# A change to a kernel

A Trainium2 kernel in raw Bass. Each change is traced through the code before it is run; then its result is given, and at the end why.

## The inputs

From the reference program:

~~~python
D_MODEL = 1024
BATCH = 1
SEQ = 512
DEPTH = 1
CHUNK = 64
D_MIX = D_MODEL
RET_WIDTH = D_MIX // 2
RET_HEADS = 4
RET_HEAD_DIM = RET_WIDTH // RET_HEADS
POOL_WIDTH = D_MIX - RET_WIDTH
POOL_WINDOWS = (2, 4, 8, 16)
POOL_GROUPS = len(POOL_WINDOWS)
POOL_GROUP_WIDTH = POOL_WIDTH // POOL_GROUPS
D_IN = 4 * RET_WIDTH + POOL_WIDTH
ROPE_BASE = 10000.0
N_EXPERTS = 32
TOP_K = 4
D_FF_EXPERT = D_MODEL
SWIGLU_LIMIT = 7.0
SWIGLU_ALPHA = 1.702
MOE_BLOCK = 128
EPS = 1e-6
kernel_name = "hybrid_retention_pool_moe_block"
_drawn_inputs = setup_inputs
def setup_inputs(seed: int = 0) -> dict:
    key = jax.random.key(seed)
    ks = jax.random.split(key, 16)
    f32 = jnp.float32
    L, E, D, F = DEPTH, N_EXPERTS, D_MODEL, D_FF_EXPERT
    return {
        "x": jax.random.normal(ks[0], (BATCH, SEQ, D), f32),
        "norm_mix_w": 1.0 + 0.02 * jax.random.normal(ks[1], (L, D), f32),
        "w_in": jax.random.normal(ks[2], (L, D, D_IN), f32) * D ** -0.5,
        "ret_norm_w": 1.0 + 0.02 * jax.random.normal(ks[3], (L, RET_WIDTH), f32),
        "w_pool": jax.random.normal(ks[4], (L, POOL_GROUPS, POOL_GROUP_WIDTH, POOL_GROUP_WIDTH), f32) * POOL_GROUP_WIDTH ** -0.5,
        "pool_scale": 1.0 + 0.02 * jax.random.normal(ks[5], (L, POOL_WIDTH), f32),
        "w_out": jax.random.normal(ks[6], (L, D_MIX, D), f32) * D_MIX ** -0.5,
        "norm_ffn_w": 1.0 + 0.02 * jax.random.normal(ks[7], (L, D), f32),
        "w_router": jax.random.normal(ks[8], (L, D, E), f32) * D ** -0.5,
        "b_router": 0.01 * jax.random.normal(ks[9], (L, E), f32),
        "w_gu": jax.random.normal(ks[10], (L, E, D, 2 * F), f32) * D ** -0.5,
        "b_gu": 0.02 * jax.random.normal(ks[11], (L, E, 2 * F), f32),
        "w_down": jax.random.normal(ks[12], (L, E, F, D), f32) * F ** -0.5,
        "b_down": 0.02 * jax.random.normal(ks[13], (L, E, D), f32),
        "norm_final_w": 1.0 + 0.02 * jax.random.normal(ks[14], (D,), f32),
    }
def setup_inputs(seed=0):
    import zlib
    import numpy as np
    out = dict(_drawn_inputs(seed))
    spreads = {}
    factors = {'ret_norm_w': 3.325, 'b_gu': 6.197, 'b_down': 7.044, 'norm_final_w': 2.87}
    for name, (base, spread) in spreads.items():
        noise = np.random.default_rng([zlib.crc32(name.encode()), seed]).standard_normal(out[name].shape)
        drawn = base * np.exp(spread * noise) if base else spread * noise
        out[name] = __import__('jax').numpy.asarray(drawn.astype(out[name].dtype))
    for name, factor in factors.items():
        out[name] = (out[name] * factor).astype(out[name].dtype)
    return out
~~~

## The kernel

This version passes the check below. Parts that the changes do not touch are left out, as marked.

~~~python
from contextlib import ExitStack
import concourse.bass as bass
from concourse import mybir
ALU = mybir.AluOpType
ACT = mybir.ActivationFunctionType
AX_X = mybir.AxisListType.X
F32 = mybir.dt.float32
BF16 = mybir.dt.bfloat16
F16 = mybir.dt.float16
I32 = mybir.dt.int32
U32 = mybir.dt.uint32
P = 128
CAP = 88
EPS = 1e-6
# ... lines 15 to 19 left out
SCALE_X = 16.0
SCALE_W = 32.0
SCALE_A = 64.0
UNSCALE = 1.0 / (SCALE_X * SCALE_W)
def build_program(nc, x, norm_mix_w, w_in, ret_norm_w, w_pool, pool_scale, w_out, norm_ffn_w, w_router,
                  b_router, w_gu, b_gu, w_down, b_down, norm_final_w, rope, decay, small, out):
    _, S, D = x.shape
    E = w_router.shape[2]
    F = w_down.shape[2]
    NT = S // P
    KD = D // P
    W = w_in.shape[2] // 5
    H = W // P
# ... lines 33 to 36 left out
    GU_CH = KD
    DN_CH = F // P // 2
    CH = GU_CH + DN_CH
    RAW = CH // 2
# ... lines 41 to 45 left out
    assert D == F and W == 512 and H == 4 and NT == 4 and GU_CH == 8 and S == 512 and PER * CAP <= 512 and CAP <= P - E
    y_rows = nc.dram_tensor("y_rows", [BLOCKS * FIRST, D], F32, kind="Internal").ap()
    with ExitStack() as ctx:
        def sb(name, shape, dt=F32):
            return ctx.enter_context(nc.sbuf_tensor(name, shape, dt))
        def sem(name):
            return ctx.enter_context(nc.semaphore(name))
        ring = sb("ring", [P, CH, SLOT])
        arena = sb("arena", [P, 24160])
# ... lines 55 to 58 left out
        x_sb = region(NT * D).rearrange("p (t d) -> p t d", t=NT)
        reg_h = region(KD * S)
        reg_vg = region(2048 + 2048 + 2560)
        reg_d = region(2048)
        reg_r = region(2048)
        reg_p = region(2112 + 1056 + 2048)
        hT = reg_h.bitcast(F16).rearrange("p (i k s) -> p i k s", i=2, k=KD)
        mixT = reg_h.rearrange("p (k s) -> p k s", k=KD)
        v_sb = reg_vg[:, 0:2048].rearrange("p (t c) -> p t c", t=NT)
# ... lines 68 to 74 stand in the diff
        rot = reg_r[:, 1024:2048].rearrange("p (b c) -> p b c", b=2)
        PADS = 16
        pT = reg_p[:, 0:2112].rearrange("p (g c) -> p g c", g=H)
        psum_a = reg_p[:, 2112:2112 + 528]
        psum_b = reg_p[:, 2640:2640 + 528]
# ... lines 80 to 82 left out
        bgu_raw = mixtok[:, 0, :]
        parts = reg_vg[:, 0:4096].bitcast(F16).rearrange("p (i t d) -> p i t d", i=2, t=NT)
        nf_row = reg_vg[:, 4096:5120]
        h2T = reg_d.rearrange("p (b k c) -> p b k c", b=2, k=KD)
        xn2 = reg_r.rearrange("p (b c) -> p b c", b=2)
        xT = reg_h[:, 0:KD * CAP].bitcast(F16).rearrange("p (i k c) -> p i k c", i=2, k=KD)
        actT = reg_h[:, 768:768 + KD * CAP].bitcast(F16).rearrange("p (i k c) -> p i k c", i=2, k=KD)
        act32 = reg_d[:, 0:PER * CAP].rearrange("p (b c) -> p b c", b=2)
        yT = reg_h[:, 1536:1536 + KD * CAP].rearrange("p (k c) -> p k c", k=KD)
# ... lines 92 to 99 left out
        def got(t):
            if t == 0:
                return reg_vg[:, 0:4096].rearrange("p (k d) -> p k d", k=TOP_K)
# ... lines 103 to 111 left out
        sm = sb("sm", [P, small.shape[1]])
        ident = sm[:, 0:128]
# ... lines 114 to 117 left out
        ranks = sm[:, 384:384 + RANKS]
        tri = sb("tri", [P, P], BF16)
        ones = sb("ones", [P, P], BF16)
        wp_sb = sb("wp_sb", [P, H, P])
        wr_sb = sb("wr_sb", [P, KD, E])
# ... lines 123 to 129 stand in the diff
        var = sb("var", [P, 16, 4])
        std = sb("std", [P, 16, 4])
        rstd = sb("rstd", [P, 16, 4])
        nwt = sb("nwt", [P, 4])
        logit = sb("logit", [P, NT, E])
        top8 = sb("top8", [P, NT, 8])
        idx8 = sb("idx8", [P, NT, 8], U32)
        idxf = sb("idxf", [P, NT, 8])
        negmax = sb("negmax", [P, NT])
        expo = sb("expo", [P, NT, TOP_K])
        esum = sb("esum", [P, NT])
        einv = sb("einv", [P, NT])
        gates = sb("gates", [P, NT, TOP_K])
        chosen = sb("chosen", [P, NT, E])
        chosen_b = sb("chosen_b", [P, NT, E], BF16)
        rank1 = sb("rank1", [P, E, NT])
        rank_row = sb("rank_row", [P, NT, E])
        passed_b = sb("passed_b", [P, NT, E])
        row_f = sb("row_f", [P, NT * TOP_K])
        row_u = sb("row_u", [P, NT * TOP_K], U32)
        fetch_gates = sb("fetch_gates", [P, NT, TOP_K])
        past_first = sb("past_first", [P, NT])
        count_i = sb("count_i", [P, E], I32)
        count_max = sb("count_max", [P, 1])
        count_max_i = sb("count_max_i", [P, 1], I32)
        ps = ctx.enter_context(nc.psum_tensor("ps", [P, 8, 512], F32))
        wide = [("z", n) for n in range(16)]
# ... lines 157 to 164 stand in the diff
            turned += [("h2", t, 0), ("h2", t, 1), ("log", t, 0), ("log", t, 1)]
        turned += [("h2", 3, 0), ("h2", 3, 1), ("log", 3, 0), ("pos", 0)]
        bank_of, turn_of = {}, {}
        for first, order in ((0, wide), (4, turned)):
            for n, key in enumerate(order):
                bank_of[key], turn_of[key] = first + n % 4, n // 4
        empty = {key for key in turned if key[0] == "log" and key[2] == 1}
        uses = [0] * 8
        for key in wide + turned:
# ... lines 174 to 177 left out
        def bank(key):
            return ps[:, bank_of[key], :]
        def take(pe, key):
            if turn_of[key]:
                pe.wait_ge(bank_free[bank_of[key]], turn_of[key])
        def emptied(eng, key):
            eng.wait_ge(bank_free[bank_of[key]], turn_of[key] + 1)
        def free(ins, key):
# ... lines 186 to 191 stand in the diff
        dec_loaded = sem("dec_loaded")
        norms_loaded = sem("norms_loaded")
        wpool_loaded = sem("wpool_loaded")
        router_loaded = sem("router_loaded")
        bgu_loaded = sem("bgu_loaded")
        rw_loaded = sem("rw_loaded")
        consts_made = sem("consts_made")
        bgu_turned = sem("bgu_turned")
        ss_ready = sem("ss_ready")
        std_ready = sem("std_ready")
        xn_ready = sem("xn_ready")
        x_turned = sem("x_turned")
        hT_ready = sem("hT_ready")
        z_done = sem("z_done")
        win_high = sem("win_high")
# ... lines 207 to 213 stand in the diff
        sig_gate = sem("sig_gate")
        silu_ready = sem("silu_ready")
        gate_ready = sem("gate_ready")
        pad_ready = sem("pad_ready")
        scores_done = sem("scores_done")
# ... lines 219 to 285 left out
        def win(c):
            return ring[:, WIN_RAW[c]:WIN_RAW[c] + 2, :].rearrange("p s c -> p (s c)")
        def win_split(c):
            return ring[:, WIN_SPLIT[c]:WIN_SPLIT[c] + 2, :].bitcast(F16)
        def win_half(a, half):
            return a[..., half * KD * W // 2:(half + 1) * KD * W // 2]
# ... lines 292 to 294 left out
        def load_chunk(sp, c, e):
            dst = ring[:, c % RAW, :]
# ... lines 297 to 299 left out
            src = w_down[0, bass.ds(e, 1), r:r + 2 * P, :].rearrange("a (j p) c -> p (a j) c", p=P)
# ... lines 301 to 328 left out
        MISC = ps[:, 6:8, :]
        GU = ps[:, 0:4, 0:PER * CAP]
        YT = ps[:, 4:6, 0:4 * CAP]
        def pe_gather(pe, i):
            for d in range(KD):
                o = (MISC if i == 0 else YT)[:, d // 4, (d % 4) * CAP:(d % 4 + 1) * CAP]
                for t in range(NT):
                    mm = pe.matmul(o, parts[:, i, t, d * P:(d + 1) * P], onehot[:, t, :],
                                   start=(t == 0), stop=(t == NT - 1), skip_group_check=True)
            return mm
        def product(pe, o, w, col, src, k, start, stop):
            for n, (i, j) in enumerate(((0, 0), (0, 1), (1, 0))):
                mm = pe.matmul(o, w[:, i, col:col + P], src[:, j, k, :], start=start and n == 0,
# ... lines 342 to 345 left out
        def pe_gu(pe, k, b):
            for j in range(PER):
                f = gu_tile(b, j)
                mm = product(pe, GU[:, b, j * CAP:(j + 1) * CAP], split_of(k), f * P, xT, k,
                             k == 0 and j == 0, k == KD - 1)
            return mm
        def pe_down(pe, f):
            for d in range(KD):
                mm = product(pe, YT[:, d // 4, (d % 4) * CAP:(d % 4 + 1) * CAP], split_of(GU_CH + f // 2),
                             (f % 2) * D + d * P, actT, f, f == 0 and d % 4 == 0, f == KD - 1)
            return mm
        def pe_turn_rows(pe):
            for d in range(KD):
                mm = pe.transpose(MISC[0:CAP, d // 4, (d % 4) * P:(d % 4 + 1) * P], yT[:, d, :], ident)
# ... lines 360 to 365 left out
        def act_xT(act, i):
            src = (MISC if i == 0 else YT)[:, :, 0:4 * CAP]
# ... lines 368 to 384 left out
        def act_ah(act, b):
            return act.activation(actT[:, 0, 2 * b:2 * b + 2, :].rearrange("p j c -> p (j c)"), act32[:, b % 2], ACT.Copy)
        def dve_al(dve, b):
            return dve.tensor_tensor(actT[:, 1, 2 * b:2 * b + 2, :].rearrange("p j c -> p (j c)"), act32[:, b % 2],
                                     actT[:, 0, 2 * b:2 * b + 2, :].rearrange("p j c -> p (j c)"), ALU.subtract)
        def act_sig(act, b):
            return act.activation(sig[:, b % 2], gub[:, b % 2, 0], ACT.Sigmoid, scale=ALPHA)
        def act_yT(act, half):
            return act.activation(yT[:, 4 * half:4 * half + 4, :].rearrange("p k c -> p (k c)"),
                                  YT[:, half, :], ACT.Copy, scale=1.0 / (SCALE_A * SCALE_W))
        def act_row(act, half, rows=y_row):
            return act.activation(rows[0:CAP, half * 512:(half + 1) * 512], MISC[0:CAP, half, :], ACT.Copy)
        def store_rows(act, row):
            return act.dma_start(y_rows[bass.ds(row, CAP), :], y_row[0:CAP, :])
        def further_blocks(eng, block, skip_block, setup=None):
            most = eng.value_load(count_max_i[0:1, 0:1], min_val=0, max_val=S)
            with eng.If(most > CAP):
                if setup:
                    setup()
                with eng.Fori(0, E) as e:
                    c = eng.value_load(count_i[0:1, bass.ds(e, 1)], min_val=0, max_val=S)
                    with eng.Fori(1, BLOCKS) as b:
                        with eng.If(c > b * CAP):
                            block(e, b, e * (BLOCKS - 1) + b)
                            eng.sem_inc(passed, 1)
# ... lines 410 to 413 left out
                eng.nop()
            with eng.Else():
                eng.nop()
            eng.nop()
            return most
# ... lines 419 to 427 stand in the diff
                elif c == 4:
                    sp.wait_ge(win_low, 3)
                    sp.wait_ge(win_pool_low, 1)
                sp.dma_start(win(c).rearrange("p (k c) -> p k c", k=KD), src).then_inc(win_loaded[c], 16)
                if c == 1:
                    sp.dma_start(reg_r[:, 0:1024], rope).then_inc(rope_loaded, 16)
                    sp.dma_start(reg_d, decay).then_inc(dec_loaded, 16)
                    sp.dma_start(rw_sb[:, :], ret_norm_w[0:1, :].to_broadcast([P, W])).then_inc(rw_loaded, 16)
                    sp.dma_start(wp_sb[:, :, :], w_pool[0].rearrange("g c d -> c g d")).then_inc(wpool_loaded, 16)
                    sp.dma_start(wr_sb[:, :, :], w_router[0].rearrange("(k p) e -> p k e", p=P)).then_inc(router_loaded, 16)
                    sp.dma_start(br_sb[:, :], b_router[0:1, :].to_broadcast([P, E])).then_inc(router_loaded, 16)
# ... lines 439 to 441 left out
            sp.wait_ge(win_low, 5)
            sp.dma_start(ring[:, 4:6, :].rearrange("p s (a c) -> p (s a) c", a=2),
                         w_out[0, W:2 * W, :].rearrange("(k p) c -> p k c", p=P)).then_inc(wout_loaded[1], 16)
            sp.wait_ge(z_done, 12)
            sp.dma_start(ring[:, 6:8, :].rearrange("p s (a c) -> p (s a) c", a=2),
                         w_out[0, 0:W, :].rearrange("(k p) c -> p k c", p=P)).then_inc(wout_loaded[0], 16)
            sp.wait_ge(win_low, 9)
            expert0((2, 3))
            sp.wait_ge(z_done, 20)
# ... lines 451 to 466 left out
            def one(e, b, n):
# ... lines 468 to 472 left out
            def skip():
                for s in range(RAW):
                    sp.sem_inc(more_loaded[s], 32)
            def clear():
                sp.wait_ge(zeros_ready, 1)
                sp.dma_start(y_rows[FIRST:BLOCKS * FIRST, :].rearrange("(n p) d -> p n d", p=P),
                             zeros.unsqueeze(1).to_broadcast([P, (BLOCKS - 1) * FIRST // P, D])).then_inc(cleared, 16)
# ... lines 480 to 486 left out
        def _(pool):
            pool.memset(ones[:, :], 1.0).then_inc(consts_made, 1)
            pool.memset(pT[:, :, 0:PADS], 0.0).then_inc(pad_ready, 1)
            pool.wait_ge(win_high, 4)
            pool.tensor_tensor(win_half(win_split(1)[:, 1], 1), win_half(win(1), 1), win_half(win_split(1)[:, 0], 1),
                               ALU.subtract).then_inc(win_pool_low, 1)
            pool.wait_ge(rw_loaded, 16)
            for t in range(NT):
                pool.wait_ge(silu_ready, t + 1)
                pool.tensor_tensor(gate_sb[:, t, :], gate_sb[:, t, :], rw_sb[:, :], ALU.mult).then_inc(gate_ready, 1)
            step = 0
            pool.wait_ge(pad_ready, 1)
            for n, g in enumerate(reversed(range(H))):
                emptied(pool, ("z", 16 + n))
                src = pT[:, g, :]
# ... lines 502 to 504 left out
                while w < WINDOWS[g]:
                    dst = psum_a if src is not psum_a else psum_b
                    pool.tensor_tensor(dst[:, w:PADS + S], src[:, w:PADS + S], src[:, 0:PADS + S - w], ALU.add)\
                        .then_inc(pool_step, 1)
                    pool.memset(dst[:, 0:w], 0.0).then_inc(pool_step, 1)
                    step += 2
                    pool.wait_ge(pool_step, step)
                    src = dst
                    w *= 2
                pool.tensor_tensor(src[:, PADS:2 * PADS], src[:, PADS:2 * PADS], corr[:, g, :], ALU.mult)\
# ... lines 515 to 541 left out
                            .then_inc(got_rows[n], 16)
            with pool.If(most > CAP):
                pool.wait_ge(cleared, 32)
                fetch(y_rows)
            with pool.Else():
                fetch(y_rows[0:FIRST - CAP, :])
# ... lines 548 to 558 stand in the diff
                norms[0] += 1
                act.wait_ge(ss_ready, r + 1)
                act.activation(std[:, r, 0:width], ss[:, r, 0:width], ACT.Sqrt, bias=eps_t[:, :], scale=1.0 / n)\
                    .then_inc(std_ready, 1)
            def first_norm(t):
                act.wait_ge(x_loaded[t], 16)
                if t >= 2:
                    act.wait_ge(x_turned, t - 1)
# ... lines 567 to 582 stand in the diff
                        act.wait_ge(win_scaled, 1)
                        act.activation(win_half(win_split(c)[:, 0], half), win_half(win(c), half), ACT.Copy)\
                            .then_inc(win_high, 1)
# ... lines 586 to 602 stand in the diff
                ins = act.activation(dst, bank(("qk", n)).rearrange("p (h c) -> p h c", h=H), ACT.Copy)
                free(ins, ("qk", n))
            def gate_sig(t):
                act.wait_ge(z_done, 8 + t + 1)
                act.activation(gate_sb[:, t, :], bank(("z", 8 + t)), ACT.Sigmoid, scale=UNSCALE).then_inc(sig_gate, 1)
            qk(0)
            qk(1)
            high_win(2)
            for n in range(2, 6):
                qk(n)
            high_win(3)
            gate_sig(0)
            qk(6)
            gate_sig(1)
            qk(7)
            gate_sig(2)
            gate_sig(3)
            high_win(4)
            for t in range(NT):
                act.wait_ge(z_done, 12 + t + 1)
                ins = act.activation(v_sb[:, t, :], bank(("z", 12 + t)), ACT.Copy, scale=UNSCALE)
                free(ins, ("z", 12 + t))
            for h in range(H):
                act.wait_ge(pv_done, h + 1)
                for j in range(NT):
                    ins = act.activation(mixtok[:, h, j * P:(j + 1) * P], bank(("pv", h))[:, j * P:(j + 1) * P],
                                         ACT.Square, accum_out=ss[:, 4 + h, j:j + 1])
                ins.then_inc(ss_ready, 1)
                root(NT, P)
                if h == H - 1:
                    act.dma_start(nf_row, norm_ffn_w[0:1, :].to_broadcast([P, D])).then_inc(nf_loaded, 16)
                act.wait_ge(z_done, 16 + h + 1)
                act.wait_ge(pad_ready, 1)
                ins = act.activation(pT[:, H - 1 - h, PADS:PADS + S], bank(("z", 16 + h)), ACT.Copy, scale=UNSCALE)
                free(ins, ("z", 16 + h))
            for h in range(H):
                act.wait_ge(mix_turned, h + 1)
# ... lines 640 to 646 stand in the diff
                free(ins, ("pool", n))
            def norm2(t):
                act.wait_ge(x2_ready, t + 1)
                if t >= 2:
                    act.wait_ge(h2_turned, t - 1)
                    act.wait_ge(parts_ready, t - 1)
                act.activation(xn2[:, t % 2], x_sb[:, t, :], ACT.Square, accum_out=ss[:, 8 + t, 0:1])\
                    .then_inc(ss_ready, 1)
                root(1, D)
            def high_part(t):
                act.wait_ge(xn2_ready, t + 1)
                act.activation(parts[:, 0, t, :], xn2[:, t % 2], ACT.Copy, scale=SCALE_X).then_inc(hi_ready, 1)
            def turned_h2(t):
# ... lines 660 to 662 left out
                for i in range(2):
                    ins = act.activation(h2T[:, t % 2, 4 * i:4 * i + 4, :].rearrange("p k c -> p (k c)"),
                                         bank(("h2", t, i)), ACT.Copy)
                    free(ins, ("h2", t, i))
# ... lines 667 to 676 left out
            def first_high(c):
                act.wait_ge(slot_loaded[c], 16)
                act.wait_ge(*((z_done, 20), (scores_done, 16), (out_done, 8))[c // 2])
# ... lines 680 to 703 left out
            act.dma_start(fin_w, norm_final_w.rearrange("(a d) -> a d", a=1).to_broadcast([P, D])).then_inc(tail_loaded, 16)
# ... lines 705 to 754 left out
            act.activation(wgT, ps[:, 0, :], ACT.Copy).then_inc(wgT_ready, 1)
# ... lines 756 to 763 left out
            def one(e, b, n):
# ... lines 765 to 784 left out
                act.wait_ge(more["turned"], n)
# ... lines 786 to 791 left out
            def skip():
                act.sem_inc(more["high"], CH)
                act.sem_inc(more["sig"], GB)
                act.sem_inc(more["ah"], GB)
                for k in ("xT", "yT", "row"):
                    act.sem_inc(more[k], 2)
                act.sem_inc(more["stored"], 16)
            further_blocks(act, one, skip, last_stored)
            for t in range(NT):
                act.wait_ge(acc_ready, 2 * t + 2)
                act.activation(o_row[:, t, :], x_sb[:, t, :], ACT.Square, accum_out=ss[:, 12 + t, 0:1])\
                    .then_inc(ss_ready, 1)
                root(1, D)
# ... lines 805 to 814 stand in the diff
                    if k % 4 == 0:
                        take(pe, ("x", t, k // 4))
                    mm = pe.transpose(bank(("x", t, k // 4))[:, (k % 4) * P:(k % 4 + 1) * P],
                                      xn1[:, t % 2, k * P:(k + 1) * P], ident)
                mm.then_inc(x_turned, 1)
            def z(n):
                c = min(n // 4, 4)
# ... lines 822 to 831 stand in the diff
                        else:
                            col = k * W + (H - 1 - (n - 16)) * P
# ... lines 834 to 840 stand in the diff
                for h in range(H):
                    mm = pe.transpose(bank(("qk", n))[:, h * P:(h + 1) * P], rot[:, n % 2, h * P:(h + 1) * P], ident)
                mm.then_inc(qk_turned, 1)
            def scores(h):
                for i in range(NT):
                    take(pe, ("s", h, i))
                    emptied(pe, ("qk", 7))
                    emptied(pe, ("qk", 6))
                    pe.matmul(bank(("s", h, i))[:, 0:S - i * P], kT[:, h, i * P:(i + 1) * P], qT[:, h, i * P:S],
                              start=True, stop=True).then_inc(scores_done, 1)
            def pv(h):
                pe.wait_ge(sT_ready, NT * (h + 1))
                for t in range(NT):
                    emptied(pe, ("z", 12 + t))
                take(pe, ("pv", h))
                for j in range(NT):
                    for i in range(j + 1):
                        off = 4 * i - i * (i - 1) // 2
                        mm = pe.matmul(bank(("pv", h))[:, j * P:(j + 1) * P],
                                       sT[:, h % 2, (off + j - i) * P:(off + j - i + 1) * P],
                                       v_sb[:, i, h * P:(h + 1) * P], start=(i == 0), stop=(i == j))
# ... lines 862 to 873 stand in the diff
            turn_qk(7)
            z(10)
            pe.wait_ge(dec_loaded, 16)
            scores(0)
            z(11)
# ... lines 879 to 886 left out
            for h in range(H):
                pe.wait_ge(mixtok_ready, h + 1)
                take(pe, ("mix", h))
                for j in range(NT):
                    mm = pe.transpose(bank(("mix", h))[:, j * P:(j + 1) * P], mixtok[:, h, j * P:(j + 1) * P], ident)
                mm.then_inc(mix_turned, 1)
            pe.wait_ge(wpool_loaded, 16)
            for n, g in enumerate(reversed(range(H))):
                pe.wait_ge(pooled_ready, n + 1)
                take(pe, ("pool", n))
                pe.matmul(bank(("pool", n)), wp_sb[:, g, :], pT[:, g, PADS:PADS + S], start=True, stop=True)\
                    .then_inc(pool_done, 1)
            for h in range(H):
                emptied(pe, ("mix", h))
            for c in range(2):
                pe.wait_ge(wout_loaded[c], 16)
            def project(m):
                t, half = m // 2, m % 2
                take(pe, ("out", m))
                for k in range(KD):
                    if m == 0 and k == H:
                        for n in range(H):
                            emptied(pe, ("pool", n))
                    mm = pe.matmul(bank(("out", m)), mixT[:, k, t * P:(t + 1) * P],
                                   wout(k)[:, half * 512:(half + 1) * 512], start=(k == 0), stop=(k == KD - 1))
                mm.then_inc(out_done, 1)
            def turn_h2(t):
                pe.wait_ge(xn2_ready, t + 1)
                for k in range(KD):
                    if k % 4 == 0:
                        take(pe, ("h2", t, k // 4))
                    mm = pe.transpose(bank(("h2", t, k // 4))[:, (k % 4) * P:(k % 4 + 1) * P],
                                      xn2[:, t % 2, k * P:(k + 1) * P], ident)
                mm.then_inc(h2_turned, 1)
            def route(t):
                emptied(pe, ("h2", t, 0))
                emptied(pe, ("h2", t, 1))
                pe.wait_ge(router_loaded, 32)
                take(pe, ("log", t, 0))
                for k in range(KD):
                    mm = pe.matmul(bank(("log", t, 0))[:, 0:E], h2T[:, t % 2, k, :], wr_sb[:, k, :],
                                   start=(k == 0), stop=(k == KD - 1))
                mm.then_inc(logits_done, 1)
            for t in range(NT):
                project(2 * t)
                if t >= 1:
                    turn_h2(t - 1)
                project(2 * t + 1)
                if t >= 1:
                    route(t - 1)
# ... lines 937 to 943 stand in the diff
                for i in range(min(t + 1, NT)):
                    mm = pe.matmul(pos[:, t * E:(t + 1) * E], (tri if i == t else ones)[:, :], chosen_b[:, i, :],
                                   start=(i == 0), stop=(i == min(t, NT - 1)))
            mm.then_inc(pos_done, 1)
            def gather(e, i):
# ... lines 949 to 958 left out
            def expert(e, first=False, last=False):
# ... lines 960 to 962 left out
                for k in range(KD):
                    split_done(pe, e, k)
                    for b in range(GB):
                        mm = pe_gu(pe, k, b)
                        if k == KD - 1:
                            mm.then_inc(gu_done, 1)
                    if k < KD - 1:
                        mm.then_inc(chunk_used, 1)
# ... lines 971 to 977 left out
                for f in range(KD):
# ... lines 979 to 983 left out
                    mm = pe_down(pe, f)
                    if f % 2 == 1 and f < KD - 1:
                        mm.then_inc(chunk_used, 1)
                    elif f == KD - 1:
                        mm.then_inc(y_done, 1)
# ... lines 989 to 994 left out
            for t in range(NT):
                mm = pe.transpose(ps[:, 0, t * P:(t + 1) * P], wg[:, t, :], ident)
            mm.then_inc(wg_turned, 1)
# ... lines 998 to 1003 left out
            def one(e, b, n):
# ... lines 1005 to 1008 left out
                for k in range(KD):
                    pe.wait_ge(more["low"], CH * (n - 1) + k + 1)
                    for i in range(GB):
                        mm = pe_gu(pe, k, i)
                    mm.then_inc(more["used"], 1)
                for f in range(KD):
# ... lines 1015 to 1017 left out
                    mm = pe_down(pe, f)
                    if f % 2 == 1:
                        mm.then_inc(more["used"], 1)
                pe.wait_ge(more["yT"], 2 * n)
                pe_turn_rows(pe).then_inc(more["turned"], 1)
                pe.wait_ge(more["stored"], 16 * n)
            def skip():
                pe.sem_inc(more["gathered"], 2)
                pe.sem_inc(more["used"], CH)
                pe.sem_inc(more["turned"], 1)
            further_blocks(pe, one, skip, last_stored)
# ... lines 1029 to 1036 left out
        def _(dve):
            steps = [0]
            def step(ins):
                ins.then_inc(dve_step, 1)
                steps[0] += 1
                dve.wait_ge(dve_step, steps[0])
            def inverse_root(r, width, n):
                dve.wait_ge(ss_ready, r + 1)
                v, y, w = var[:, r, 0:width], rstd[:, r, 0:width], nwt[:, 0:width]
                step(dve.tensor_scalar(v, ss[:, r, 0:width], 1.0 / n, EPS, ALU.mult, ALU.add))
                dve.wait_ge(std_ready, r + 1)
                step(dve.reciprocal(y, std[:, r, 0:width]))
# ... lines 1049 to 1102 stand in the diff
                if n >= 2:
                    dve.wait_ge(qk_turned, n - 1)
                    dve.wait_ge(rot_ready, n - 1)
                zz = bank(("z", n)).rearrange("p (h c) -> p h c", h=H)
                dst = rot[:, n % 2].rearrange("p (h c) -> p h c", h=H)
                tmp = sT[:, n % 2, 0:512].rearrange("p (h c) -> p h c", h=H)
                cb = rope_c[:, t, :].unsqueeze(1).to_broadcast([P, H, P])
                sb_ = rope_s[:, t, :].unsqueeze(1).to_broadcast([P, H, P])
                dve.tensor_tensor(dst, zz, cb, ALU.mult)
                dve.tensor_tensor(tmp[:, :, 0:64], zz[:, :, 64:128], sb_[:, :, 0:64], ALU.mult)
                ins = dve.tensor_tensor(tmp[:, :, 64:128], zz[:, :, 0:64], sb_[:, :, 64:128], ALU.mult)
                free(ins, ("z", n))
                emptied(dve, ("z", n))
                dve.tensor_tensor(dst, dst, tmp, ALU.add).then_inc(rot_ready, 1)
            def silu(t):
                dve.wait_ge(sig_gate, t + 1)
                ins = dve.scalar_tensor_tensor(gate_sb[:, t, :], bank(("z", 8 + t)), UNSCALE, gate_sb[:, t, :],
                                               ALU.mult, ALU.mult)
                free(ins, ("z", 8 + t))
                emptied(dve, ("z", 8 + t))
                dve.sem_inc(silu_ready, 1)
            def decayed(h):
# ... lines 1125 to 1127 left out
                for i in range(NT):
                    n = S - i * P
                    dve.wait_ge(scores_done, NT * h + i + 1)
                    ins = dve.tensor_tensor(sT[:, h % 2, off:off + n], bank(("s", h, i))[:, 0:n], dec[:, h, 0:n], ALU.mult)
                    free(ins, ("s", h, i))
                    off += n
                emptied(dve, ("s", h, 3))
                dve.sem_inc(sT_ready, NT)
            def head_norm(h):
                inverse_root(4 + h, NT, P)
                dve.wait_ge(gate_ready, NT)
                for j in range(NT):
                    ins = dve.scalar_tensor_tensor(
                        mixtok[:, h, j * P:(j + 1) * P], bank(("pv", h))[:, j * P:(j + 1) * P], rstd[:, 4 + h, j:j + 1],
                        gate_sb[:, j, h * P:(h + 1) * P], ALU.mult, ALU.mult)
                free(ins, ("pv", h))
                emptied(dve, ("pv", h))
                dve.sem_inc(mixtok_ready, 1)
# ... lines 1146 to 1151 stand in the diff
            dve.wait_ge(rot_ready, 8)
            low_win(3, 0)
            silu(0)
            low_win(3, 1)
            silu(1)
# ... lines 1157 to 1160 left out
            low_win(4, 0)
            low_win(4, 1)
            def pooled(n):
# ... lines 1164 to 1166 left out
                dve.scalar_tensor_tensor(pT[:, g, PADS:PADS + S], s[:, PADS:PADS + S], 1.0 / WINDOWS[g],
                                         pT[:, g, PADS:PADS + S], ALU.mult, ALU.subtract).then_inc(pooled_ready, 1)
# ... lines 1169 to 1178 left out
            def residual(t):
                for half in range(2):
                    m = 2 * t + half
                    dve.wait_ge(out_done, m + 1)
                    xs = x_sb[:, t, half * 512:(half + 1) * 512]
                    ins = dve.tensor_tensor(xs, bank(("out", m)), xs, ALU.add)
# ... lines 1185 to 1187 left out
                dve.sem_inc(x2_ready, 1)
            def normed(t):
# ... lines 1190 to 1192 left out
                dve.scalar_tensor_tensor(xn2[:, t % 2], x_sb[:, t, :], rstd[:, 8 + t, 0:1], nf_row,
                                         ALU.mult, ALU.mult).then_inc(xn2_ready, 1)
            def low_part(t):
                dve.wait_ge(hi_ready, t + 1)
                dve.scalar_tensor_tensor(parts[:, 1, t, :], xn2[:, t % 2], SCALE_X, parts[:, 0, t, :],
                                         ALU.mult, ALU.subtract).then_inc(parts_ready, 1)
# ... lines 1199 to 1202 left out
            def choose(t):
# ... lines 1204 to 1206 left out
                ins = dve.tensor_tensor(logit[:, t, :], bank(("log", t, 0))[:, 0:E], br_sb[:, :], ALU.add)
# ... lines 1208 to 1216 left out
                dve.tensor_scalar(negmax[:, t:t + 1], top8[:, t, 0:1], -1.0, None, ALU.mult).then_inc(top_ready, 1)
# ... lines 1218 to 1236 left out
            ins = dve.tensor_copy(count_max_i[:, :], count_max[:, :])
            step(ins)
            ins = dve.tensor_tensor(rank_row[:, :, :], rank1[:, :, :].rearrange("p e t -> p t e"),
# ... lines 1240 to 1242 left out
            dve.sem_inc(counts_ready, 1)
            def rows_and_gates():
# ... lines 1245 to 1268 left out
                dve.sem_inc(routed, 1)
# ... lines 1270 to 1324 left out
            def one(e, b, n):
# ... lines 1326 to 1349 left out
            def skip():
                dve.sem_inc(more["onehot"], 1)
                dve.sem_inc(more["low"], CH)
                dve.sem_inc(more["prod"], 2 * GB)
                for k in ("biased", "glu", "act32", "act"):
                    dve.sem_inc(more[k], GB)
            further_blocks(dve, one, skip, last_stored)
            dve.wait_ge(tail_loaded, 32)
            def add_row(t, k):
                dve.wait_ge(got_rows[t * TOP_K + k], 16)
                ins = dve.scalar_tensor_tensor(x_sb[:, t, :], got(t)[:, k, :], fetch_gates[:, t, k:k + 1],
# ... lines 1361 to 1367 left out
            def finish(t):
                inverse_root(12 + t, 1, D)
                dve.scalar_tensor_tensor(o_row[:, t, :], x_sb[:, t, :], rstd[:, 12 + t, 0:1], fin_w,
                                         ALU.mult, ALU.mult).then_inc(out_ready, 1)
# ... lines 1372 to 1386 left out
    half = P // 2
# ... lines 1388 to 1430 left out
~~~

## The check

Each version is built for the chip and then run in the instruction-level simulator with its race detector on. The run must end, and the outputs must be finite and agree with the reference within bounds. A version can fail by a data race, a semaphore race, a deadlock, NaN or inf, wrong values, a read of memory that it has not written, or a refusal by the build. The simulator fills memory that was never written with NaN and refuses most reads of bytes that still belong to an earlier tile. The race detector takes semaphore waits and drains, with what follows from them, as order. Queue order serves between TensorE's matmuls and transposes, except in the row-tile case below; on another engine it does not order a compute instruction's write after an earlier compute instruction's read, whatever the distance. It also counts as data races, when nothing orders them, two engines on one PSUM bank and 32-partition quadrant, reads included; two matmuls from different row tiles of one tiling mode into one bank and quadrant; and two Pool instructions in which different Q7 cores both read or both write the same 16 partitions, the cores being counted from each operand's start partition. A wait on an engine's compute instruction covers its earlier compute instructions. Most reads of SBUF or PSUM bytes last written under another tensor's name are refused, padding included.

## Change 1, to the kernel above

~~~diff
--- before.py
+++ after.py
@@ -68,7 +68,7 @@
         gate_sb = reg_vg[:, 2048:4096].rearrange("p (t c) -> p t c", t=NT)
         sT = reg_vg[:, 4096:6656].rearrange("p (b c) -> p b c", b=2)
         xn1 = reg_vg[:, 0:2048].rearrange("p (b c) -> p b c", b=2)
-        h32 = reg_vg[:, 2048:4096].rearrange("p (b k c) -> p b k c", b=2, k=KD)
+        nm_row = reg_vg[:, 2048:3072]
         dec = reg_d.rearrange("p (h c) -> p h c", h=H)
         rope_c = reg_r[:, 0:512].rearrange("p (t c) -> p t c", t=NT)
         rope_s = reg_r[:, 512:1024].rearrange("p (t c) -> p t c", t=NT)
@@ -123,7 +123,6 @@
         br_sb = sb("br_sb", [P, E])
         rw_sb = sb("rw_sb", [P, W])
         bguT = sb("bguT", [P, E, NF])
-        nm_w = sb("nm_w", [P, KD])
         ps_w = sb("ps_w", [P, H])
         eps_t = sb("eps_t", [P, 1])
         ss = sb("ss", [P, 16, 4])
@@ -157,8 +156,8 @@
         for h in range(H):
             wide += [("pv", h), ("z", 16 + h)]
         wide += [("pool", g) for g in range(H)] + [("out", m) for m in range(2 * NT)]
-        turned = [("bgu", j) for j in range(4)] + [("x", t, i) for t in range(NT) for i in range(2)]
-        turned += [("qk", n) for n in range(8)]
+        turned = [("x", t, i) for t in range(NT) for i in range(2)]
+        turned += [("qk", n) for n in range(2)] + [("bgu", j) for j in range(4)] + [("qk", n) for n in range(2, 8)]
         turned += [("s", h, i) for h in range(H) for i in range(NT)]
         turned += [("mix", h) for h in range(H)]
         for t in range(NT - 1):
@@ -186,6 +185,7 @@
             ins.then_inc(bank_free[bank_of[key]], 1)
         x_loaded = [sem(f"x_loaded{t}") for t in range(NT)]
         win_loaded = [sem(f"win_loaded{c}") for c in range(5)]
+        win0_loaded = sem("win0_loaded")
         wout_loaded = [sem(f"wout_loaded{c}") for c in range(2)]
         small_loaded = sem("small_loaded")
         rope_loaded = sem("rope_loaded")
@@ -207,7 +207,9 @@
         win_low = sem("win_low")
         win_scaled = sem("win_scaled")
         win_pool_low = sem("win_pool_low")
-        h32_ready = sem("h32_ready")
+        root_table = sem("root_table")
+        nm_loaded = sem("nm_loaded")
+        eps_made = sem("eps_made")
         h_high = sem("h_high")
         rot_ready = sem("rot_ready")
         qk_turned = sem("qk_turned")
@@ -419,9 +421,19 @@
         block = ctx.enter_context(nc.Block())
         @block.sync
         def _(sp):
-            for t in range(NT):
+            def load_x(t):
                 sp.dma_start(x_sb[:, t, :], xt_d[:, t, :]).then_inc(x_loaded[t], 16)
-            for c in range(5):
+            def load_win0(half):
+                src = w_in[0, half * D // 2:(half + 1) * D // 2, 0:W].rearrange("(k p) c -> p k c", p=P)
+                dst = win_half(win(0), half).rearrange("p (k c) -> p k c", k=KD // 2)
+                sp.dma_start(dst, src).then_inc(win_loaded[0] if half else win0_loaded, 16)
+            load_x(0)
+            load_win0(0)
+            load_x(1)
+            load_win0(1)
+            load_x(2)
+            load_x(3)
+            for c in range(1, 5):
                 src = w_in[0, :, win_cols[c] * W:(win_cols[c] + 1) * W].rearrange("(k p) c -> p k c", p=P)
                 if c == 3:
                     sp.wait_ge(win_low, 2)
@@ -548,11 +560,14 @@
             pool.nop()
         @block.scalar
         def _(act):
+            act.dma_start(nm_row, norm_mix_w[0:1, :].to_broadcast([P, D])).then_inc(nm_loaded, 16)
             act.dma_start(sm[:, :], small).then_inc(small_loaded, 16)
-            with nc.allow_non_contiguous_dma(reason="1024 weights, one on each partition and tile"):
-                act.dma_start(nm_w[:, :], norm_mix_w[0].rearrange("(k p) -> p k", p=P)).then_inc(norms_loaded, 16)
+            act.dma_start(bgu_raw[:, :], b_gu[0].rearrange("e (q c) -> (e q) c", q=4)).then_inc(bgu_loaded, 16)
+            with nc.allow_non_contiguous_dma(reason="512 weights, one on each partition and group"):
                 act.dma_start(ps_w[:, :], pool_scale[0].rearrange("(g p) -> p g", p=P)).then_inc(norms_loaded, 16)
-            act.dma_start(bgu_raw[:, :], b_gu[0].rearrange("e (q c) -> (e q) c", q=4)).then_inc(bgu_loaded, 16)
+            act.wait_ge(eps_made, 1)
+            act.activation(std[:, 15, 0:1], eps_t[:, :], ACT.Sqrt).then_inc(root_table, 1)
+            act.wait_ge(root_table, 1)
             norms = [0]
             def root(width, n):
                 r = norms[0]
@@ -567,16 +582,19 @@
                 act.activation(xn1[:, t % 2], x_sb[:, t, :], ACT.Square, accum_out=ss[:, t, 0:1]).then_inc(ss_ready, 1)
                 root(1, D)
             def turned_h(t):
-                act.wait_ge(h32_ready, t + 1)
-                act.activation(hT[:, 0, :, t * P:(t + 1) * P], h32[:, t % 2], ACT.Copy, scale=SCALE_X)\
-                    .then_inc(h_high, 1)
+                act.wait_ge(x_turned, t + 1)
+                for i in range(2):
+                    act.activation(hT[:, 0, 4 * i:4 * i + 4, t * P:(t + 1) * P],
+                                   bank(("x", t, i)).rearrange("p (k c) -> p k c", k=4), ACT.Copy, scale=SCALE_X)\
+                        .then_inc(h_high, 1)
             def high_win(c):
-                act.wait_ge(win_loaded[c], 16)
+                if c > 0:
+                    act.wait_ge(win_loaded[c], 16)
                 if c == 2 or c == 3:
                     act.wait_ge(z_done, 4 * (c - 1))
                 elif c == 4:
                     act.wait_ge(win_low, 7)
-                for half in range(2):
+                for half in (0, 1):
                     if c == 1 and half == 1:
                         act.activation(win_half(win(c), half), win_half(win(c), half), ACT.Copy, scale=SCALE_W)\
                             .then_inc(win_scaled, 1)
@@ -586,17 +604,21 @@
                         continue
                     act.activation(win_half(win_split(c)[:, 0], half), win_half(win(c), half), ACT.Copy,
                                    scale=SCALE_W).then_inc(win_high, 1)
-            act.wait_ge(consts_made, 3)
+            def high_win0(half):
+                act.wait_ge(win_loaded[0] if half else win0_loaded, 16)
+                act.activation(win_half(win_split(0)[:, 0], half), win_half(win(0), half), ACT.Copy,
+                               scale=SCALE_W).then_inc(win_high, 1)
             first_norm(0)
             first_norm(1)
+            high_win0(0)
             turned_h(0)
-            high_win(0)
             first_norm(2)
             turned_h(1)
+            high_win0(1)
             first_norm(3)
-            high_win(1)
             turned_h(2)
             turned_h(3)
+            high_win(1)
             def qk(n):
                 act.wait_ge(qk_turned, n + 1)
                 dst = (qT if n < 4 else kT)[:, :, (n % 4) * P:(n % 4 + 1) * P]
@@ -640,7 +662,7 @@
                 act.wait_ge(z_done, 20)
                 ins = act.activation(mixT[:, h, :], bank(("mix", h)), ACT.Copy)
                 free(ins, ("mix", h))
-            act.wait_ge(norms_loaded, 32)
+            act.wait_ge(norms_loaded, 16)
             for n, g in enumerate(reversed(range(H))):
                 act.wait_ge(pool_done, n + 1)
                 ins = act.activation(mixT[:, H + g, :], bank(("pool", n)), ACT.Copy, scale=ps_w[:, g:g + 1])
@@ -805,10 +827,11 @@
         @block.tensor
         def _(pe):
             pe.wait_ge(small_loaded, 16)
-            pe.wait_ge(bgu_loaded, 16)
-            for j in range(4):
-                take(pe, ("bgu", j))
-                pe.transpose(bank(("bgu", j))[:, 0:P], bgu_raw[:, j * P:(j + 1) * P], ident).then_inc(bgu_turned, 1)
+            def turn_bgu():
+                pe.wait_ge(bgu_loaded, 16)
+                for j in range(4):
+                    take(pe, ("bgu", j))
+                    pe.transpose(bank(("bgu", j))[:, 0:P], bgu_raw[:, j * P:(j + 1) * P], ident).then_inc(bgu_turned, 1)
             def turn_x(t):
                 pe.wait_ge(xn_ready, t + 1)
                 for k in range(KD):
@@ -822,10 +845,10 @@
                 pe.wait_ge(win_low, 2 * c + (2 if c == 0 else 1))
                 if c == 1:
                     pe.wait_ge(win_pool_low, 1)
-                if n < 4:
-                    pe.wait_ge(hT_ready, n + 1)
                 take(pe, ("z", n))
-                for k in range(KD):
+                half_k(n, c, range(KD)).then_inc(z_done, 1)
+            def half_k(n, c, ks):
+                for k in ks:
                     for step, (i, j) in enumerate(((0, 0), (0, 1), (1, 0))):
                         if c < 4:
                             lhsT, rhs = hT[:, i, k, (n % 4) * P:(n % 4 + 1) * P], win_split(c)[:, j, k * W:(k + 1) * W]
@@ -834,7 +857,17 @@
                             lhsT, rhs = win_split(c)[:, i, col:col + P], hT[:, j, k, :]
                         mm = pe.matmul(bank(("z", n)), lhsT, rhs, start=(k == 0 and step == 0),
                                        stop=(k == KD - 1 and step == 2))
-                mm.then_inc(z_done, 1)
+                return mm
+            def first_z(n, half):
+                if half == 0:
+                    pe.wait_ge(hT_ready, 2 * n + 1)
+                    take(pe, ("z", n))
+                pe.wait_ge(win_low, half + 1)
+                if half == 1:
+                    pe.wait_ge(hT_ready, 2 * n + 2)
+                mm = half_k(n, 0, range(4 * half, 4 * half + 4))
+                if half == 1:
+                    mm.then_inc(z_done, 1)
             def turn_qk(n):
                 pe.wait_ge(rot_ready, n + 1)
                 take(pe, ("qk", n))
@@ -862,12 +895,22 @@
                 mm.then_inc(pv_done, 1)
             turn_x(0)
             turn_x(1)
-            for n in range(8):
+            first_z(0, 0)
+            turn_x(2)
+            first_z(1, 0)
+            turn_x(3)
+            first_z(0, 1)
+            first_z(1, 1)
+            first_z(2, 0)
+            first_z(2, 1)
+            turn_qk(0)
+            first_z(3, 0)
+            first_z(3, 1)
+            turn_qk(1)
+            turn_bgu()
+            for n in range(4, 8):
                 z(n)
-                if n < 2:
-                    turn_x(n + 2)
-                else:
-                    turn_qk(n - 2)
+                turn_qk(n - 2)
             z(8)
             turn_qk(6)
             z(9)
@@ -937,7 +980,7 @@
             turn_h2(3)
             route(3)
             take(pe, ("pos", 0))
-            pe.wait_ge(consts_made, 3)
+            pe.wait_ge(consts_made, 2)
             pe.wait_ge(chosen_ready, NT)
             pos = bank(("pos", 0))
             for t in range(NT + 1):
@@ -1049,54 +1092,48 @@
                 step(dve.tensor_tensor(w, y, y, ALU.mult))
                 step(dve.scalar_tensor_tensor(w, w, -0.5, v, ALU.mult, ALU.mult))
                 step(dve.scalar_tensor_tensor(y, w, 1.5, y, ALU.add, ALU.mult))
-            dve.memset(eps_t[:, :], EPS).then_inc(consts_made, 1)
+            dve.memset(eps_t[:, :], EPS).then_inc(eps_made, 1)
             dve.wait_ge(small_loaded, 16)
             dve.tensor_copy(tri[:, :], tri_f).then_inc(consts_made, 1)
-            dve.wait_ge(norms_loaded, 32)
-            def turned_h(t):
-                dve.wait_ge(x_turned, t + 1)
+            def low_h(t):
                 for i in range(2):
-                    ins = dve.tensor_tensor(
-                        h32[:, t % 2, 4 * i:4 * i + 4, :], bank(("x", t, i)).rearrange("p (k c) -> p k c", k=4),
-                        nm_w[:, 4 * i:4 * i + 4].unsqueeze(2).to_broadcast([P, 4, P]), ALU.mult)
+                    dve.wait_ge(h_high, 2 * t + i + 1)
+                    ins = dve.scalar_tensor_tensor(
+                        hT[:, 1, 4 * i:4 * i + 4, t * P:(t + 1) * P],
+                        bank(("x", t, i)).rearrange("p (k c) -> p k c", k=4), SCALE_X,
+                        hT[:, 0, 4 * i:4 * i + 4, t * P:(t + 1) * P], ALU.mult, ALU.subtract)
                     free(ins, ("x", t, i))
-                emptied(dve, ("x", t, 0))
-                emptied(dve, ("x", t, 1))
-                dve.sem_inc(h32_ready, 1)
-            def low_h(t):
-                dve.wait_ge(h_high, t + 1)
-                dve.scalar_tensor_tensor(hT[:, 1, :, t * P:(t + 1) * P], h32[:, t % 2], SCALE_X,
-                                         hT[:, 0, :, t * P:(t + 1) * P], ALU.mult, ALU.subtract).then_inc(hT_ready, 1)
+                    emptied(dve, ("x", t, i))
+                    dve.sem_inc(hT_ready, 1)
             def low_win(c, half):
                 dve.wait_ge(win_high, 2 * c + half + 1)
                 dve.scalar_tensor_tensor(win_half(win_split(c)[:, 1], half), win_half(win(c), half), SCALE_W,
                                          win_half(win_split(c)[:, 0], half), ALU.mult, ALU.subtract).then_inc(win_low, 1)
-            for t in range(NT):
-                if t == 2:
-                    low_h(0)
-                    low_win(0, 0)
-                    low_win(0, 1)
+            def first_norm(t):
                 inverse_root(t, 1, D)
-                dve.tensor_scalar(xn1[:, t % 2], x_sb[:, t, :], rstd[:, t, 0:1], None, ALU.mult).then_inc(xn_ready, 1)
                 if t == 0:
-                    for j in range(4):
-                        dve.wait_ge(bgu_turned, j + 1)
-                        dst = bguT[:, :, :].rearrange("p e (ql b qh r) -> p e qh ql b r", ql=2, b=2, qh=2)[
-                            :, :, :, :, j // 2, j % 2]
-                        ins = dve.tensor_copy(dst, bank(("bgu", j))[:, 0:P].rearrange(
-                            "p (e qh ql) -> p e qh ql", e=E, qh=2))
-                        free(ins, ("bgu", j))
-                if t >= 3:
-                    low_h(t - 2)
-                if t >= 1:
-                    if t >= 3:
-                        dve.wait_ge(hT_ready, t - 2)
-                    turned_h(t - 1)
-            low_h(NT - 2)
+                    dve.wait_ge(nm_loaded, 16)
+                dve.scalar_tensor_tensor(xn1[:, t % 2], x_sb[:, t, :], rstd[:, t, 0:1], nm_row,
+                                         ALU.mult, ALU.mult).then_inc(xn_ready, 1)
+            first_norm(0)
+            first_norm(1)
+            low_win(0, 0)
+            low_h(0)
+            first_norm(2)
+            low_h(1)
+            low_win(0, 1)
+            first_norm(3)
+            low_h(2)
+            low_h(3)
             low_win(1, 0)
-            dve.wait_ge(hT_ready, NT - 2)
-            turned_h(NT - 1)
-            low_h(NT - 1)
+            def turned_bgu():
+                for j in range(4):
+                    dve.wait_ge(bgu_turned, j + 1)
+                    dst = bguT[:, :, :].rearrange("p e (ql b qh r) -> p e qh ql b r", ql=2, b=2, qh=2)[
+                        :, :, :, :, j // 2, j % 2]
+                    ins = dve.tensor_copy(dst, bank(("bgu", j))[:, 0:P].rearrange(
+                        "p (e qh ql) -> p e qh ql", e=E, qh=2))
+                    free(ins, ("bgu", j))
             def rotate(n):
                 t = n % 4
                 dve.wait_ge(z_done, n + 1)
@@ -1146,6 +1183,8 @@
             dve.wait_ge(rope_loaded, 16)
             for n in range(8):
                 rotate(n)
+                if n == 1:
+                    turned_bgu()
                 if n in (3, 4):
                     low_win(2, n - 3)
             dve.wait_ge(dec_loaded, 16)
~~~

### Trace

1. The hunks in the diff's order.
 - `h32` goes and `nm_row = reg_vg[:, 2048:3072]` comes; `nm_w` goes.
 - `turned` is reordered: x, qk 0-1, bgu, qk 2-7 (banks 4-7).
 - Semaphores: `win0_loaded`, `root_table`, `nm_loaded` and `eps_made` are added, `h32_ready` is removed.
 - SP: window 0 is loaded in two halves among the x tiles.
 - ACT: a row load of the norm weight, a later bgu load, a Sqrt warm-up into `std[:, 15, 0:1]`, `turned_h` reading PSUM directly, `high_win0`, a new order, `norms_loaded` 32 to 16.
 - PE: `turn_bgu`, `half_k`, `first_z`, a new order, `consts_made` 3 to 2.
 - DVE: `low_h` reads PSUM, `first_norm` multiplies by `nm_row`, `turned_bgu` moves after `rotate(1)`.

2. Banks first. Indices in `turned` are: x 0-7, qk0 8, qk1 9, bgu 10-13, qk2-7 14-19. Bank 4 holds x(0,0), x(2,0), qk0, bgu2, qk4 at turns 0-4. Bank 5 holds x(0,1), x(2,1), qk1, bgu3, qk5. Bank 6 holds x(1,0), x(3,0), bgu0, qk2, qk6, and bank 7 follows with bgu1. The first 20 entries remain 20, so the score keys keep banks and turns. PE issues its takes in that order, and each `take` waits for the previous owner's `free`, so mixed ACT and DVE increments on one `bank_free` cannot overtake.

3. Do two engines meet in one x bank? ACT waits `x_turned, t + 1`, reads bank (t,0), then (t,1), and each read increments `h_high`. DVE waits `h_high, 2 * t + i + 1` before reading the same bank, then frees it. At t=0, i=0 the wait is 1: ACT may still be reading bank 5 while DVE reads bank 4, and the PSUM page makes different banks safe. At t=3, i=1 the wait is 8, the last increment. PE re-enters bank 4 in `turn_x(2)` only at `bank_free[4] >= 1`. `dve.wait_ge(h_high, 2 * t + i + 1)` orders each pair.

4. Operands of `low_h`: in0 is one PSUM tensor [P,4,128], in1 an fp16 slice of `hT[:, 0]`, output an fp16 slice of `hT[:, 1]`. Only one input is PSUM and the output is SBUF, which the PSUM page allows. The value is 16·x minus its high half, as before. The norm weight now multiplies along the free axis before the transpose, where `nm_row` holds feature d in column d on every partition. The product is unchanged.

5. Is `hT` complete when read? `hT_ready` rises by `dve.sem_inc` only after `emptied(dve, ("x", t, i))`, which waits for the increment attached to that DVE instruction. `first_z(n, 0)` waits 2n+1 and uses k 0-3; `first_z(n, 1)` waits 2n+2 and uses k 4-7. For n=0 that is 1 and 2, for n=3 it is 7 and 8. `z(4)` has no such wait, yet PE has passed `hT_ready` 8 by then.

6. Window 0: half 0 covers rows 0-511, k 0-3, and `win_half(win(0), 0)` is the first 4·W columns. ACT's increments of `win_high` are 1 and 2 from `high_win0`, then 3 and 4 from `high_win(1)`. DVE's `low_win(0,0)`, `(0,1)`, `(1,0)` wait 1, 2, 3. `win_low` reaches 1, 2, 3, matching `half + 1` and `z(4)`'s 2·1+1 = 3. Pool's 4 and SP's `win_low, 2` before chunk 3 keep their meaning.

7. Accumulation: `first_z(0,0)` and `(1,0)` leave banks 0 and 1 open while other work runs. `start` holds only at k=0, step 0. A later start in bank 1 clears only its own bank by the PSUM page, and the transposes go to banks 4-7. `z_done` is incremented in order 0, 1, 2, 3.

8. Does the new order stall? DVE runs norm 0, norm 1, low_win(0,0), low_h(0), norm 2, low_h(1), low_win(0,1), norm 3, low_h(2), low_h(3), low_win(1,0). ACT runs norm 0, 1, high 0, turned 0, norm 2, turned 1, high 1, norm 3, turned 2, turned 3, high_win(1).
 - DVE's norm 2 needs ACT's norm 2, which needs `x_turned` 1 from `turn_x(0)`.
 - PE's `turn_x(2)` sits behind `first_z(0,0)`, needing `hT_ready` 1 and `win_low` 1, both earlier on DVE.
 - `turn_x(3)` sits behind `first_z(1,0)`, needing 3 from `low_h(1)`; of PE's work that depends on `x_turned` 2 only.
 - `low_h(3)` needs `turn_x(3)`, whose `xn_ready` 4 comes from DVE's norm 3 before it.
 No cycle appears here.

9. The next stretch: `turn_qk(0)` precedes `first_z(3,0)` and needs `rotate(0)`, which follows `low_win(1,0)`. That needs ACT's `high_win(1)`, which needs no later PE work. `turn_bgu` needs banks 6 and 7 from `low_h(3)`, and banks 4 and 5 from ACT's `qk(0)` and `qk(1)`, which stand before `high_win(2)`. DVE's `turned_bgu` follows `rotate(1)`, and PE reaches `turn_bgu` after `turn_qk(1)`. `turn_qk(2)` then waits for bgu0 freed and `rot_ready` 3; `rotate(2)` needs `qk_turned` 1. All of these precede it.

10. Reuse of SBUF. `nm_row` lies under `gate_sb[:, 0:2]`. ACT writes that in `gate_sig(0)` after `z_done` 9; the last read, DVE norm 3, raised `xn_ready` 4, on which PE waited before z(8). `xn1[t%2]` is rewritten by ACT behind `act.wait_ge(x_turned, t - 1)` and by DVE behind `ss_ready`. The final step of `inverse_root` waits before `rstd` becomes a scalar operand. `nm_row` has its own wait, `dve.wait_ge(nm_loaded, 16)`.

11. Removed waits. `eps_t` was covered by ACT's `consts_made, 3`; now `act.wait_ge(eps_made, 1)` covers it, and `consts_made` has Pool's `ones` plus `tri` = 2 for PE. `norms_loaded` has one printed DMA, hence 16. The warm-up write to `std[:, 15, 0:1]` is complete at `root_table` 1, before row 15's real write. `bgu_raw` under `mixtok` is read by PE long before `pv_done` lets ACT overwrite it. The `bguT` copies reach later DVE readers through bgu3's free, PE's take of qk5 and the later waits.
 The `mixtok` definition and any further waits on these semaphores are left out.

12. Weighing: no fault was found in the printed lines. The riskiest new access is DVE's read in `low_h` of a PSUM bank that ACT also reads, closed by `dve.wait_ge(h_high, 2 * t + i + 1)`. Next comes `nm_row` under `gate_sb`, closed through `xn_ready` and `z_done`. The forecast is a pass, with the remaining risk in unprinted lines.

Verdict before the run: it passes the check (chance of passing: 87 in 100).

### Result

The version passed the check. It also gave the right result on a Trainium2 chip.

## Why change 1 passed

A near version failed with a semaphore race:

~~~text
SemaphoreRace: DVE (I-5236) increments semaphore 128:consts_made from 2 to 3 and is not ordered after Activation (I-624)'s wait for it >= 2, which can be met by Pool (I-373) (incremented it to 1) and also by this update: on hardware the wait may pass after either.
~~~

From that version to this one:

~~~diff
--- before.py
+++ after.py
@@ -210,4 +210,5 @@
         root_table = sem("root_table")
         nm_loaded = sem("nm_loaded")
+        eps_made = sem("eps_made")
         h_high = sem("h_high")
         rot_ready = sem("rot_ready")
@@ -565,5 +566,5 @@
             with nc.allow_non_contiguous_dma(reason="512 weights, one on each partition and group"):
                 act.dma_start(ps_w[:, :], pool_scale[0].rearrange("(g p) -> p g", p=P)).then_inc(norms_loaded, 16)
-            act.wait_ge(consts_made, 2)
+            act.wait_ge(eps_made, 1)
             act.activation(std[:, 15, 0:1], eps_t[:, :], ACT.Sqrt).then_inc(root_table, 1)
             act.wait_ge(root_table, 1)
@@ -980,5 +981,5 @@
             route(3)
             take(pe, ("pos", 0))
-            pe.wait_ge(consts_made, 3)
+            pe.wait_ge(consts_made, 2)
             pe.wait_ge(chosen_ready, NT)
             pos = bank(("pos", 0))
@@ -1092,5 +1093,5 @@
                 step(dve.scalar_tensor_tensor(w, w, -0.5, v, ALU.mult, ALU.mult))
                 step(dve.scalar_tensor_tensor(y, w, 1.5, y, ALU.add, ALU.mult))
-            dve.memset(eps_t[:, :], EPS).then_inc(consts_made, 1)
+            dve.memset(eps_t[:, :], EPS).then_inc(eps_made, 1)
             dve.wait_ge(small_loaded, 16)
             dve.tensor_copy(tri[:, :], tri_f).then_inc(consts_made, 1)
~~~

The place most easily broken is the Sqrt warm-up on the Scalar engine, which reads `eps_t` almost at once. `act.wait_ge(eps_made, 1)` keeps it right: `eps_made` has one printed increment, on `dve.memset(eps_t[:, :], EPS)`, so value 1 can mean only that the memset is done.

In the near version that wait was `act.wait_ge(consts_made, 2)`. Three instructions raised `consts_made`: Pool's memset of `ones`, the Vector memset of `eps_t`, and the Vector copy into `tri`. The message says the Vector increment from 2 to 3 is not ordered after the wait for 2, which Pool's increment or that update may meet. The id is not tied to a line; it is likely the `tri` copy, held only by `small_loaded`. A count of 2 among three increments does not name which two have landed: Pool's and the memset's, or the memset's and the `tri` copy's. The memset comes before the copy on its engine and so is in both sets; the message reports the ambiguity of the count, not a missing memset. The rule comes from the message and the check.

The parent's waits for 3 needed all increments. Now PE's `pe.wait_ge(consts_made, 2)` again needs all that remain, `ones` and `tri`. The PSUM sharing in `low_h` is ordered by `h_high`.

The trace in hindsight. The forecast was right. Step 11 decided it: it paired `eps_made` with the warm-up and counted `consts_made` as `ones` plus `tri` = 2, without spelling out that a wait below the total can be ambiguous. Recounted: bgu at indices 10-13, `hT_ready` 1 to 8, `win_high` 1 to 4 and `norms_loaded` 16 all hold. One detail is false: step 1 speaks of a later bgu load, but the diff moves that load ahead of the `ps_w` load, where it had been the last of the four. It has its own semaphore, `bgu_loaded`, so the verdict does not rest on this. Step 11 rests on left-out lines for `mixtok` and further waits, and says so; the pass settles that doubt for the simulator, and the correct chip result was also reported.

To carry over. When a change makes an engine wait for only part of a shared semaphore's increments from several engines, check that the count can be met by one set only; a wait for all of them, or a semaphore of its own, removes the ambiguity.
